# A change to a kernel

A Trainium2 kernel in Tile. Each change is traced through the code before it is run; then its result is given, and at the end why.

## The inputs

From the reference program:

~~~python
D_MODEL = 1024
BATCH = 1
SEQ = 512
DEPTH = 1
NSA_HEADS = 8
NSA_KV_HEADS = 2
NSA_GROUP = NSA_HEADS // NSA_KV_HEADS
NSA_HEAD_DIM = 128
CMP_BLOCK = 32
CMP_STRIDE = 16
CMP_HIDDEN = 256
SEL_BLOCK = 64
SEL_TOPK = 16
WINDOW = 512
NSA_Q_BLOCK = 64
MLA_HEADS = 8
MLA_Q_RANK = 384
MLA_KV_RANK = 256
MLA_NOPE_DIM = 128
MLA_ROPE_DIM = 64
MLA_QK_DIM = MLA_NOPE_DIM + MLA_ROPE_DIM
MLA_V_DIM = 128
MLA_Q_BLOCK = 128
D_FF = 2816
CONV_WIDTH = 3
ROPE_THETA = 10000.0
NORM_EPS = 1e-6
NEG_INF = -1e30
SEL_FORCE = 1e9
W_NSA_Q = NSA_HEADS * NSA_HEAD_DIM
W_NSA_KV = NSA_KV_HEADS * NSA_HEAD_DIM
IN_SPLITS = (W_NSA_Q,
             W_NSA_KV, W_NSA_KV,
             W_NSA_KV, W_NSA_KV,
             W_NSA_KV, W_NSA_KV,
             3 * NSA_HEADS,
             MLA_Q_RANK, MLA_KV_RANK,
             MLA_ROPE_DIM,
             2 * D_MODEL)
IN_WIDTH = sum(IN_SPLITS)
IN_OFFSETS = tuple(int(v) for v in np.cumsum(IN_SPLITS)[:-1])
~~~

The reference program's inputs, by name, type and shape:

~~~text
x: float32 [1, 512, 1024]
c: float32 [1, 1024]
w_ada: float32 [1, 1024, 6144]
b_ada: float32 [1, 6144]
attn_norm: float32 [1, 1024]
ffn_norm: float32 [1, 1024]
w_in: float32 [1, 1024, 5336]
nsa_q_norm: float32 [1, 128]
nsa_kc_norm: float32 [1, 128]
nsa_ks_norm: float32 [1, 128]
nsa_kw_norm: float32 [1, 128]
cmp_k_pe: float32 [1, 32, 128]
cmp_k_w1: float32 [1, 4096, 256]
cmp_k_w2: float32 [1, 256, 128]
cmp_v_pe: float32 [1, 32, 128]
cmp_v_w1: float32 [1, 4096, 256]
cmp_v_w2: float32 [1, 256, 128]
mla_cq_norm: float32 [1, 384]
mla_ckv_norm: float32 [1, 256]
w_uq: float32 [1, 384, 1536]
w_ukv: float32 [1, 256, 2048]
mla_q_norm: float32 [1, 192]
mla_k_norm: float32 [1, 192]
w_o: float32 [1, 1024, 1024]
w_up: float32 [1, 1024, 5632]
w_conv: float32 [1, 3, 5632]
b_conv: float32 [1, 5632]
w_down: float32 [1, 2816, 1024]
~~~

## The kernel

This version passes the check below. Parts that the changes do not touch are left out, as marked.

~~~python
from contextlib import ExitStack
import numpy as np
import concourse.bass as bass
import concourse.tile as tile
from concourse import mybir
from concourse._compat import with_exitstack
from concourse.masks import make_identity
F32 = mybir.dt.float32
F32R = mybir.dt.float32r
BF16 = mybir.dt.bfloat16
AF = mybir.ActivationFunctionType
ALU = mybir.AluOpType
AX = mybir.AxisListType
P = 128
S = 512
D = 1024
NT = S // P
KD = D // P
HD = 128
EPS = 1e-6
NEG = -1e30
DFF = 2816
NF = DFF // P
O_Q, O_KC, O_VC, O_KS, O_VS, O_KW, O_VW = 0, 1024, 1280, 1536, 1792, 2048, 2304
O_NG, O_CQ, O_CKV, O_KR, O_BG = 2560, 2584, 2968, 3224, 3288
QK = 192
TABW = 1793
RD = 64
XS = ((0, 0, 1, 1), (1, 1, 1, 1))
@with_exitstack
def tile_hybrid_layer(
    ctx: ExitStack,
    tc: tile.TileContext,
    x, w_ada, b_ada, w_in, cmp_k_w1, cmp_v_w1, w_uq, w_ukv, w_o, w_up, w_down,
    vec_a, vec_b, vec_c, row_cq, row_ckv, row_g, cmp_w2, tab, rope_c, rope_s,
    out,
    dbg=None,
):
    nc = tc.nc
    vec, act, pool, pe = nc.vector, nc.scalar, nc.gpsimd, nc.tensor
    dma = nc.sync.dma_start
    dma2 = nc.gpsimd.dma_start
    const = ctx.enter_context(tc.tile_pool(name="const", bufs=1))
    big = ctx.enter_context(tc.tile_pool(name="big", bufs=1))
    wp = ctx.enter_context(tc.tile_pool(name="wp", bufs=1))
    pj = ctx.enter_context(tc.tile_pool(name="pj", bufs=1))
    sm = ctx.enter_context(tc.tile_pool(name="sm", bufs=4))
    ps = ctx.enter_context(tc.tile_pool(name="ps", bufs=2, space=bass.MemoryType.PSUM))
    def dump(name, ap):
        if dbg is not None and name in dbg:
            dma2(dbg[name], ap)
    BANKS = {"S": 2, "T": 2, "O": 1, "G": 2, "F": 1}
    def bank(tag):
        return ps.tile([P, 512], F32, name="ps" + tag, tag=tag, bufs=BANKS[tag])
    BIG = {"hT": 16, "U": 8, "KV": 8, "cq": 10, "q": 4, "ml": 12}
    def slot(tag, name, dtype=F32):
        return big.tile([P, 512], dtype, name=name, tag=tag, bufs=BIG[tag])
    def f(ap):
        return ap.bitcast(F32)
    def split(hi, lo, src):
        act.activation(hi, src, AF.Copy)
        vec.tensor_sub(lo, src, f(hi))
    def mm(o, lhsT, rhs, start, stop):
        pe.matmul(o, lhsT, rhs, start=start, stop=stop, skip_group_check=True)
    def mm3(o, ah, al, bh, bl, start, stop):
        mm(o, ah, bh, start, False)
        mm(o, ah, bl, False, False)
        mm(o, al, bh, False, stop)
    def raw_unit():
        return wp.tile([P, 512], F32, name="wr", tag="wr", bufs=5)
    def load_w(segs, k0, kk, raw=None):
        n = sum(g[2] for g in segs)
        assert kk * n <= 512
        raw = raw_unit() if raw is None else raw
        wh = wp.tile([P, 512], F32R, name="wh", tag="wh", bufs=4)
        wl = wp.tile([P, 512], F32R, name="wl", tag="wl", bufs=4)
        rv, hv, lv = (a[:, :kk * n].rearrange("p (k n) -> p k n", k=kk) for a in (raw, wh, wl))
        at = 0
        for src, c0, m in segs:
            dma(rv[:, :, at:at + m],
                src[k0 * P:(k0 + kk) * P, c0:c0 + m].rearrange("(k p) n -> p k n", p=P))
            at += m
        split(wh[:, :kk * n], wl[:, :kk * n], raw[:, :kk * n])
        return hv, lv
    def gemv_step(acc, w, k, init):
        if k == 0 and init:
            vec.tensor_scalar(acc, w, csil[:, 0:1], None, op0=ALU.mult)
        else:
            vec.scalar_tensor_tensor(acc, w, csil[:, k:k + 1], acc, op0=ALU.mult, op1=ALU.add)
    def gemv(acc, c0, init, ks=range(KD)):
        for k in ks:
            w = raw_unit()
            dma(w, w_ada[k * P:(k + 1) * P, c0:c0 + 512])
            gemv_step(acc, w, k, init)
    def rstd(o, ss, n, shape):
        ms = sm.tile(list(shape), F32, name="ms", tag="ms")
        vec.tensor_scalar(ms, ss, 1.0 / n, EPS, op0=ALU.mult, op1=ALU.add)
        nh = neghalf[:shape[0]]
        nh = nh.to_broadcast(list(shape)) if len(shape) == 2 else nh.unsqueeze(2).to_broadcast(list(shape))
        pool.tensor_tensor(o, ms, nh, op=ALU.pow)
    ident = const.tile([P, P], F32, name="ident")
    make_identity(nc, ident)
    identb = const.tile([P, P], BF16, name="identb")
    vec.tensor_copy(identb, ident)
    neghalf = const.tile([P, 1], F32, name="neghalf")
    vec.memset(neghalf, -0.5)
    ones = const.tile([P, P], F32, name="ones")
    vec.memset(ones, 1.0)
    fold = const.tile([P, 64], F32, name="fold")
    vec.tensor_add(fold, ident[:, 0:64], ident[:, 64:128])
    colA = const.tile([P, 64], F32, name="colA")
    colB = const.tile([P, 76], F32, name="colB")
    gcol = const.tile([P, 1], F32, name="gcol")
    qcol = const.tile([P, 1], F32, name="qcol")
    csil = const.tile([P, KD], F32, name="csil")
    cw = const.tile([P, 4, 2 * NF], F32, name="cw")
    pe_t = colB[:, 12:76]
    mA = const.tile([P, KD], F32, name="mA")
    mS = const.tile([P, KD], F32, name="mS")
    fA = const.tile([P, KD], F32, name="fA")
    fS = const.tile([P, KD], F32, name="fS")
    maskb = const.tile([P, P], BF16, name="maskb")
    tabs = const.tile([P, TABW], F32, name="tabs")
    CT, ST = tabs[:, 0:512], tabs[:, 512:1024]
    mC = tabs[:, 1024:1280].rearrange("p (t d) -> p t d", t=NT)
    mSn = tabs[:, 1280:1536].rearrange("p (t d) -> p t d", t=NT)
    maskc = tabs[:, 1536:1664].rearrange("p (t n) -> p t n", t=NT)
    md, rowc = tabs[:, 1664:1792], tabs[:, 1792:1793]
    rowg = const.tile([P, 384], F32, name="rowg")
    g_mk, g_mq = rowg[:, 0:RD], rowg[:, RD:2 * RD]
    g_k = rowg[:, P:3 * P].rearrange("p (a d) -> p a d", a=2)
    gates = const.tile([P, 24, NT], F32, name="gates")
    krr = const.tile([P, NT, RD], F32, name="krr")
    krp = const.tile([P, NT, 2, RD], F32, name="krp")
    pool.memset(krp, 0.0)
    sskr = const.tile([P, NT], F32, name="sskr")
    kch = const.tile([P, 64], F32R, name="kch")
    kcl = const.tile([P, 64], F32R, name="kcl")
    vch = const.tile([32, 2, HD], F32R, name="vch")
    vcl = const.tile([32, 2, HD], F32R, name="vcl")
    hTh, hTl = [], []
    cqT, ckvT = [], []
    def gemm256(segs, post, lhs=None, side=None, per=0):
        lh, ll = lhs or (hTh, hTl)
        bs = [bank("G"), bank("G")]
        for u in range(4):
            wh, wl = load_w(segs, 2 * u, 2)
            for kk in range(2):
                k = 2 * u + kk
                for t in range(NT):
                    ts = slice(t * P, (t + 1) * P)
                    mm3(bs[t // 2][:, (t % 2) * 256:(t % 2 + 1) * 256], lh[k][:, ts], ll[k][:, ts],
                        wh[:, kk, :], wl[:, kk, :], t % 2 == 0 and k == 0, k == KD - 1)
            for _ in range(per):
                next(side, None)
        for th in range(2):
            post(th, bs[th])
    def rope_2x2(b, th, gain, m, name, C_t, S_t):
        qg = pj.tile([P, 512], F32, name=name, tag="qg")
        vec.tensor_mul(qg.rearrange("p (t e) -> p t e", t=m), b.rearrange("p (t e) -> p t e", t=m), gain)
        a1 = pj.tile([P, 512], F32, name="a1", tag="t1")
        a2 = pj.tile([P, 512], F32, name="a2", tag="t2")
        Cv = C_t[:, 2 * th:2 * th + 2, :].unsqueeze(2).to_broadcast([P, 2, 2, HD])
        vec.tensor_tensor(a1.rearrange("p (t h d) -> p t h d", t=2, h=2),
                          qg.rearrange("p (t h d) -> p t h d", t=2, h=2), Cv, op=ALU.mult)
        sv = S_t[:, 2 * th:2 * th + 2, :]
        vec.tensor_tensor(
            a2.rearrange("p (t h x d) -> p t h x d", t=2, h=2, x=2),
            bass.AP(tensor=qg.tensor, offset=qg.offset + 64,
                    ap=[qg.ap[0], [256, 2], [128, 2], [-64, 2], [1, 64]]),
            bass.AP(tensor=sv.tensor, offset=sv.offset, ap=[sv.ap[0], [HD, 2], [0, 2], [64, 2], [1, 64]]),
            op=ALU.mult)
        vec.tensor_add(a1, a1, a2)
        return a1
    def sumsq(b, dst):
        n = b.shape[-1]
        sq = pj.tile([P, QK], F32, name="sq", tag="sqs")
        act.activation(sq[:, 0:n], b, AF.Square, accum_out=dst)
    KV = {}
    def kv_group(g, s1=None, s2=None):
# ... lines 181 to 184 left out
        def post_k(th, b):
            if not tabl:
                for src in (rope_c, rope_s):
                    tt_ = raw_unit().rearrange("p (t d) -> p t d", t=NT)
                    dma(tt_, src)
                    tabl.append(tt_)
            s4 = sm.tile([P, 4], F32, name="s4")
            for i in range(4):
                sumsq(b[:, i * HD:(i + 1) * HD], s4[:, i:i + 1])
            r4 = sm.tile([P, 4], F32, name="r4")
            rstd(r4, s4, HD, [P, 4])
            gk = g_k.rearrange("p a d -> p (a d)")[:, None, :].to_broadcast([P, 2, 256])
            a = rope_2x2(b, th, gk, 2, "kg", tabl[0], tabl[1])
            kn = pj.tile([P, 512], F32, name="kn", tag="qg")
            vec.tensor_mul(kn.rearrange("p (a d) -> p a d", a=4), a.rearrange("p (a d) -> p a d", a=4),
                           r4.unsqueeze(2).to_broadcast([P, 4, HD]))
            tr = bank("F")
            for br in range(2):
# ... lines 203 to 205 left out
            for br in range(2):
                cs = slice(th * 256, (th + 1) * 256)
                split(Kt[br][0][:, cs], Kt[br][1][:, cs], tr[:, br * 256:(br + 1) * 256])
        gemm256([(w_in, O_KS + g * P, P), (w_in, O_KW + g * P, P)], post_k, None, s1, 4 if s1 else 0)
        V = []
        def post_v(th, b):
            vh, vl = slot("KV", f"Vh{th}", F32R), slot("KV", f"Vl{th}", F32R)
            split(vh, vl, b)
            V.append((vh, vl))
        gemm256([(w_in, O_VS + g * P, P), (w_in, O_VW + g * P, P)], post_v, None, s2, 4 if s2 else 0)
        KV[g] = (Kt, V)
    NQ = {}
    def q_head(h):
        b = bank("G")
        for u in range(2):
            wh, wl = load_w([(w_in, O_Q + h * P, P)], 4 * u, 4)
            for kk in range(4):
                k = 4 * u + kk
                mm3(b, wh[:, kk, :], wl[:, kk, :], hTh[k], hTl[k], k == 0, k == KD - 1)
        qg = pj.tile([P, 512], F32, name="qgT", tag="qg")
        act.activation(qg, b, AF.Copy, scale=qcol)
        sq = pj.tile([P, 512], F32, name="sqT", tag="t1")
        act.activation(sq, b, AF.Square)
        sb = bank("F")
        for t in range(NT):
            mm(sb[:, t:t + 1], sq[:, t * P:(t + 1) * P], ones[:, 0:1], True, True)
        rq = sm.tile([P, NT], F32, name="rq", tag="rq")
        rstd(rq, sb[:, 0:NT], HD, [P, NT])
        a2 = pj.tile([P, 512], F32, name="a2", tag="t2")
        vec.tensor_mul(a2[0:64, :], qg[64:128, :], ST[64:128, :])
        vec.tensor_mul(a2[64:128, :], qg[0:64, :], ST[0:64, :])
        a1 = pj.tile([P, 512], F32, name="a1", tag="t1")
        vec.tensor_mul(a1, qg, CT)
        vec.tensor_add(a1, a1, a2)
        qh, ql = slot("q", "qh", F32R), slot("q", "ql", F32R)
        split(qh, ql, a1)
        NQ[h] = (qh, ql, rq)
    MQ = {}
    def mla_q_pair(p):
# ... lines 245 to 247 left out
        ss = sm.tile([P, 2, NT], F32, name="ssm", tag="ssm")
        rq = sm.tile([P, 2, NT], F32, name="rm", tag="rm")
        sl = [load_w([(w_uq, p * 384, 384)], k, 1) for k in range(3)]
        for th in range(2):
            qn = pj.tile([P, 2, 2, HD], F32, name="qn", tag="qn")
            qr = pj.tile([P, 2, 2, RD], F32, name="qr", tag="qr")
            for tt in range(2):
# ... lines 255 to 257 left out
                for k in range(3):
                    wh, wl = sl[k]
                    mm3(b[:, 0:384], cqT[k][0][:, ts], cqT[k][1][:, ts], wh[:, 0, :], wl[:, 0, :],
                        k == 0, k == 2)
                bv = b[:, 0:384].rearrange("p (h e) -> p h e", h=2)
                for h in range(2):
                    sumsq(bv[:, h, :], ss[:, h, t:t + 1])
                act.activation(qn[:, tt], bv[:, :, 0:HD], AF.Copy)
                vec.tensor_mul(qr[:, tt], bv[:, :, HD:QK], g_mq[:, None, :].to_broadcast([P, 2, RD]))
            a1 = pj.tile([P, 512], F32, name="a1", tag="t1")
            a2 = pj.tile([P, 512], F32, name="a2", tag="t2")
            cv = mC[:, 2 * th:2 * th + 2, :].unsqueeze(2).to_broadcast([P, 2, 2, RD])
            vec.tensor_tensor(a1[:, 0:256].rearrange("p (t h d) -> p t h d", t=2, h=2), qr, cv, op=ALU.mult)
            sv = mSn[:, 2 * th:2 * th + 2, :]
            vec.tensor_tensor(
                a2[:, 0:256].rearrange("p (t h x d) -> p t h x d", t=2, h=2, x=2),
                bass.AP(tensor=qr.tensor, offset=qr.offset + 32,
                        ap=[qr.ap[0], [128, 2], [64, 2], [-32, 2], [1, 32]]),
                bass.AP(tensor=sv.tensor, offset=sv.offset, ap=[sv.ap[0], [RD, 2], [0, 2], [32, 2], [1, 32]]),
                op=ALU.mult)
            vec.tensor_add(a1[:, 0:256], a1[:, 0:256], a2[:, 0:256])
            cs = slice(th * 256, (th + 1) * 256)
            tr = bank("F")
            for h in range(2):
                for tt in range(2):
                    pe.transpose(tr[:, (h * 2 + tt) * P:(h * 2 + tt + 1) * P], qn[:, tt, h, :], ident)
            for h in range(2):
                tv = tr[:, h * 256:(h + 1) * 256]
                act.activation(qnh[h][:, cs], tv, AF.Copy, scale=gcol)
                vec.scalar_tensor_tensor(qnl[h][:, cs], tv, gcol, f(qnh[h][:, cs]), op0=ALU.mult, op1=ALU.subtract)
            tr = bank("F")
            for tt in range(2):
                pe.transpose(tr[:, tt * P:(tt + 1) * P], a1[:, tt * P:(tt + 1) * P], ident)
            split(qrh[:, cs], qrl[:, cs], tr[:, 0:256])
        rstd(rq.rearrange("p h t -> p (h t)"), ss.rearrange("p h t -> p (h t)"), QK, [P, 8])
        MQ[p] = (qnh, qnl, qrh, qrl, rq)
    MK = {}
    def mla_kv(h):
        knh, knl = slot("ml", "knh", F32R), slot("ml", "knl", F32R)
        krh, krl = slot("ml", "krh", F32R), slot("ml", "krl", F32R)
        vh, vl = slot("ml", "vh", F32R), slot("ml", "vl", F32R)
        wh, wl = load_w([(w_ukv, h * 256, 256)], 0, 2)
        kraw = pj.tile([P, NT, HD], F32, name="kraw", tag="qn")
        ss = sm.tile([P, NT], F32, name="ssk", tag="ssk")
        for th in range(2):
            b = bank("G")
            for tt in range(2):
                t = 2 * th + tt
                ts = slice(t * P, (t + 1) * P)
                for k in range(2):
                    mm3(b[:, tt * 256:(tt + 1) * 256], ckvT[k][0][:, ts], ckvT[k][1][:, ts], wh[:, k, :], wl[:, k, :],
                        tt == 0 and k == 0, k == 1)
            bv = b.rearrange("p (t e) -> p t e", t=2)
            t2 = slice(2 * th, 2 * th + 2)
# ... lines 312 to 314 left out
            v2 = slice(th * 256, (th + 1) * 256)
            split(vh[:, v2].rearrange("p (t d) -> p t d", t=2), vl[:, v2].rearrange("p (t d) -> p t d", t=2),
                  bv[:, :, HD:256])
        tot = sm.tile([P, NT], F32, name="tot", tag="tot")
        vec.tensor_add(tot, ss, sskr)
        rk = sm.tile([P, NT], F32, name="rk", tag="rk")
        rstd(rk, tot, QK, [P, NT])
        vec.tensor_mul(kraw, kraw, rk.unsqueeze(2).to_broadcast([P, NT, HD]))
        vec.tensor_mul(krp[:, :, h % 2, :], krr, rk.unsqueeze(2).to_broadcast([P, NT, RD]))
        tr = bank("F")
        for t in range(NT):
            pe.transpose(tr[:, t * P:(t + 1) * P], kraw[:, t, :], ident)
        split(knh, knl, tr)
        tr = bank("F")
        for t in range(NT):
            pe.transpose(tr[:, t * P:(t + 1) * P], krp[:, t].rearrange("p a d -> p (a d)"), ident)
        r0 = RD * (h % 2)
        split(krh[r0:r0 + RD, :], krl[r0:r0 + RD, :], tr[r0:r0 + RD, :])
        MK[h] = (knh, knl, krh, krl, vh, vl)
    with tc.tile_pool(name="p1", bufs=1) as p1:
        def p2k(name, dtype=F32):
            return p1.tile([P, 512], dtype, name=name, tag="p2k", bufs=8)
        xt = [[p2k(f"x{t}_{i}") for i in range(2)] for t in range(NT)]
        qs = [slot("q", f"qs{i}") for i in range(4)]
        rowsA = p1.tile([64, P], F32, name="rowsA")
        dma(rowsA, vec_a)
        for t in range(NT):
            for i in range(2):
                dma(xt[t][i], x[t * P:(t + 1) * P, i * 512:(i + 1) * 512])
        tr = bank("T")
        pe.transpose(tr[:, 0:64], rowsA, ident[0:64, 0:64])
        vec.tensor_copy(colA, tr[:, 0:64])
        cth = sm.tile([P, KD], F32, name="cth")
        act.activation(cth, colA[:, 0:8], AF.Tanh, scale=0.5)
        vec.scalar_tensor_tensor(csil, cth, 1.0, colA[:, 0:8], op0=ALU.add, op1=ALU.mult)
        vec.tensor_scalar(csil, csil, 0.5, None, op0=ALU.mult)
        ssh = sm.tile([P, NT, 2], F32, name="ssh")
        ssx = sm.tile([P, NT], F32, name="ssx")
        rsx = sm.tile([P, NT], F32, name="rsx")
        for t in range(NT):
            for i in range(2):
                scr = pj.tile([P, 512], F32, name="scr", tag="qg")
                act.activation(scr, xt[t][i], AF.Square, accum_out=ssh[:, t, i:i + 1])
            if t % 2:
                t2 = slice(t - 1, t + 1)
# ... lines 360 to 362 left out
        def x_half(i):
            for t in range(NT):
                if XS[i][t]:
                    act.activation(xt[t][i], xt[t][i], AF.Copy, scale=rsx[:, t:t + 1])
                else:
                    vec.tensor_scalar(xt[t][i], xt[t][i], rsx[:, t:t + 1], None, op0=ALU.mult)
            for k in range(4 * i, 4 * i + 4):
                tr = bank("T")
                for t in range(NT):
                    pe.transpose(tr[:, t * P:(t + 1) * P], xt[t][i][:, (k % 4) * P:(k % 4 + 1) * P], ident)
                xk = slot("KV", f"xnT{k}")
                act.activation(xk, tr, AF.Copy)
                xnT.append(xk)
        x_half(0)
        ACC = {}
        def mod_acc(j):
            if j % 2 == 0:
                acc = slot("U", "acc")
                for k in range(KD):
                    a = slot("ml", "ada")
                    dma(a.rearrange("p (s n) -> p s n", s=2),
                        w_ada[k * P:(k + 1) * P, 0:2 * D].rearrange("p (s n) -> p s n", s=2)[:, :, j * P:(j + 2) * P])
                    gemv_step(acc, a, k, True)
                for i in range(2):
                    ACC[j + i] = [acc[:, s * 256 + i * P:s * 256 + (i + 1) * P] for s in range(2)]
        def mod_cols(j):
            b = bank("T")
            for s in range(2):
                mm(b[:, s:s + 1], ACC[j][s], ones[:, 0:1], True, True)
            vec.tensor_add(mS[:, j:j + 1], b[:, 0:1], colA[:, 16 + j:17 + j])
            bp = sm.tile([P, 1], F32, name="bp")
            vec.scalar_tensor_tensor(bp, b[:, 1:2], 1.0, colA[:, 24 + j:25 + j], op0=ALU.add, op1=ALU.add)
            vec.tensor_mul(mA[:, j:j + 1], bp, colA[:, 8 + j:9 + j])
        rowsB = p1.tile([76, P], F32, name="rowsB")
        rows2, rows3 = qs[3][0:88, 256:384], qs[3][0:88, 384:512]
        gcq = qs[0][:, 0:384]
        gckv = qs[1][:, 0:256]
        w2kv = qs[2].rearrange("p (a d) -> p a d", a=4)
        late = [(rowsB, vec_b), (gcq, row_cq.to_broadcast([P, 384])), (tabs, tab),
                (gckv, row_ckv.to_broadcast([P, 256])), (rowg, row_g.to_broadcast([P, 384])),
                (w2kv, cmp_w2), (rows2, vec_c[0:88, :]), (rows3, vec_c[88:176, :])]
        def late_load(i):
            for dst, src in late[i:i + 1]:
                tc.keep_in_program_order(dma(dst, src))
        bA = [bank("G"), bank("G"), bank("S"), bank("S")]
        bF = [bank("O"), bank("F"), None]
        wk = {}
        def prep(k):
            mod_acc(k)
            mod_cols(k)
            wk[k] = (load_w([(w_in, O_NG, 408)], k, 1, slot("cq", "wr1")),
                     load_w([(w_in, O_KC, 384)], k, 1, slot("cq", "wr2")))
            late_load(k)
            h = pj.tile([P, 512], F32, name="h", tag="t1")
            act.activation(h, xnT[k], AF.Identity, scale=mA[:, k:k + 1], bias=mS[:, k:k + 1])
            hh, hl = slot("hT", f"hTh{k}", F32R), slot("hT", f"hTl{k}", F32R)
            split(hh, hl, h)
            hTh.append(hh)
            hTl.append(hl)
        prep(0)
        x_half(1)
        for k in range(KD):
            if k + 1 < KD:
                prep(k + 1)
            if k == 0:
                bF[2] = bank("T")
            hh, hl = hTh[k], hTl[k]
            (w1h, w1l), (w2h, w2l) = wk[k]
            st, sp = k == 0, k == KD - 1
            for t in range(NT):
                ts = slice(t * P, (t + 1) * P)
# ... lines 434 to 439 left out
        vec.tensor_copy(colB, tr[:, 0:76])
        vec.tensor_scalar(qcol, colB[:, 11:12], HD ** -0.5, None, op0=ALU.mult)
        vec.tensor_scalar(gcol, colB[:, 9:10], colB[:, 10:11], QK ** -0.5, op0=ALU.mult, op1=ALU.mult)
        gt = p1.tile([P, NT, 24], F32, name="gt")
        cqn, ckvn = [], []
        for t in range(NT):
            b = bA[t]
            act.activation(gt[:, t, :], b[:, 0:24], AF.Tanh, scale=0.5)
            s1 = sm.tile([P, 1], F32, name="s1")
            sq = pj.tile([P, 512], F32, name="sq", tag="t2")
            act.activation(sq[:, 0:384], b[:, 24:408], AF.Square, accum_out=s1)
            r1 = sm.tile([P, 1], F32, name="r1")
            rstd(r1, s1, 384, [P, 1])
            cn = slot("ml", f"cqn{t}")
            vec.scalar_tensor_tensor(cn[:, 0:384], b[:, 24:408], r1, gcq, op0=ALU.mult, op1=ALU.mult)
            cqn.append(cn)
        vec.tensor_scalar(gates.rearrange("p g t -> p t g"), gt, 0.5, 0.5, op0=ALU.mult, op1=ALU.add)
        for h in range(8):
            vec.tensor_mul(gates[:, 3 * h, 0:1], gates[:, 3 * h, 0:1], rowc)
        bB = [bank("G"), bank("G"), bank("S"), bank("S")]
        bV1 = bank("F")
        for k in range(KD):
            wh, wl = load_w([(w_in, O_CKV, 320), (w_in, O_VC + P, P)], k, 1)
            st, sp = k == 0, k == KD - 1
            for t in range(NT):
                ts = slice(t * P, (t + 1) * P)
                mm3(bB[t][:, 0:320], hTh[k][:, ts], hTl[k][:, ts], wh[:, 0, 0:320], wl[:, 0, 0:320], st, sp)
            mm3(bV1, wh[:, 0, 320:448], wl[:, 0, 320:448], hTh[k], hTl[k], st, sp)
        kc, vc = [], []
        for g in range(2):
            b = bF[g]
            a1 = pj.tile([P, 512], F32, name="a1", tag="t1")
            a2 = pj.tile([P, 512], F32, name="a2", tag="t2")
            vec.tensor_mul(a1, b, CT)
            vec.tensor_mul(a2[0:64, :], b[64:128, :], ST[64:128, :])
            vec.tensor_mul(a2[64:128, :], b[0:64, :], ST[0:64, :])
            o = slot("U", f"kc{g}")
            vec.tensor_add(o, a1, a2)
            kc.append(o)
        for g, b in enumerate((bF[2], bV1)):
            o = slot("U", f"vc{g}")
            act.activation(o, b, AF.Copy)
            vc.append(o)
        gkr = g_mk
        for t in range(NT):
            b = bB[t]
            s1 = sm.tile([P, 1], F32, name="s1")
            sq = pj.tile([P, 512], F32, name="sq", tag="t2")
            act.activation(sq[:, 0:256], b[:, 0:256], AF.Square, accum_out=s1)
            act.activation(sq[:, 256:320], b[:, 256:320], AF.Square, accum_out=sskr[:, t:t + 1])
            r1 = sm.tile([P, 1], F32, name="r1")
# ... lines 491 to 502 left out
        vec.tensor_add(krr, k1, k2)
        for src, nk, dst, nm in ((cqn, 3, cqT, "cqT"), (ckvn, 2, ckvT, "ckvT")):
            for k in range(nk):
                tr = bank("F")
                for t in range(NT):
                    pe.transpose(tr[:, t * P:(t + 1) * P], src[t][:, k * P:(k + 1) * P], ident)
                hh, hl = slot("cq", f"{nm}h{k}", F32R), slot("cq", f"{nm}l{k}", F32R)
                split(hh, hl, tr)
                dst.append((hh, hl))
        vec.tensor_scalar(g_mq, g_mq, QK ** -0.5, None, op0=ALU.mult)
        vec.tensor_copy(maskb, md)
        for i, rows in enumerate((rows2, rows3)):
            tr = bank("T")
            pe.transpose(tr[:, 0:88], rows, ident[0:88, 0:88])
            vec.tensor_copy(cw[:, 2 * i:2 * i + 2, :], tr[:, 0:88].rearrange("p (a b) -> p a b", a=2))
        def compress(src, off, w1, w2, done):
            H = bank("O")
            for b in range(2):
                n = 32 - b
                Xs = [p2k("X", F32R).rearrange("p (l m) -> p l m", l=4) for _ in range(4)]
                for g in range(2):
                    tmp = pj.tile([P, 512], F32, name="xtmp", tag="qn")
                    tv = tmp.rearrange("p (l n) -> p l n", l=16)
                    if b:
                        pool.memset(tv[:, :, 31:32], 0.0)
                    sv = src[g].rearrange("p (n l) -> p l n", l=16)[:, :, b:32]
                    pb = pe_t[:, off + 16 * b:off + 16 * b + 16].unsqueeze(2).to_broadcast([P, 16, n])
                    vec.tensor_add(tv[:, :, 0:n], sv, pb)
                    for h in range(4):
                        X = Xs[h]
                        split(X[:, :, g * 32:(g + 1) * 32], X[:, :, 64 + g * 32:64 + (g + 1) * 32],
                              tv[:, h * 4:(h + 1) * 4, :])
                for u in range(8):
                    wh, wl = load_w([(w1, 0, 256)], 16 * b + 2 * u, 2)
                    for l in range(2):
                        ll = 2 * u + l
                        X = Xs[ll // 4][:, ll % 4, :]
                        mm(H[:, 0:256], X, wh[:, l, :], b == 0 and ll == 0, False)
                        mm(H[:, 0:256], X, wl[:, l, :], False, b == 1 and ll == 15)
                    yield
            hs = pj.tile([P, 512], F32, name="hs", tag="qn")
            act.activation(hs[:, 0:256], H[:, 0:256], AF.Copy)
            ht = bank("T")
            for i in range(2):
                mm(ht[:, i * 64:(i + 1) * 64], hs[:, i * P:(i + 1) * P], fold, True, True)
            th = pj.tile([P, 512], F32, name="th", tag="kr")
            act.activation(th[:, 0:128], ht[:, 0:128], AF.Tanh, scale=0.5)
            vec.scalar_tensor_tensor(th[:, 128:256], th[:, 0:128], 1.0, ht[:, 0:128], op0=ALU.add, op1=ALU.mult)
            vec.tensor_scalar(th[:, 256:384], th[:, 128:256], 0.5, None, op0=ALU.mult)
            o = bank("T")
            for g in range(2):
                for i in range(2):
                    mm(o[0:32, g * P:(g + 1) * P], th[:, 256 + i * 64 + g * 32:256 + i * 64 + g * 32 + 32],
                       w2[:, i, :], i == 0, i == 1)
            done(o[0:32, 0:256].rearrange("p (g d) -> p g d", g=2))
        def done_k(o):
            sq = pj.tile([P, 512], F32, name="sqc", tag="qn")
            sqv = sq[0:32, 0:256].rearrange("p (g d) -> p g d", g=2)
            act.activation(sqv, o, AF.Square)
            s2 = sm.tile([32, 2], F32, name="s2c")
            vec.reduce_sum(s2, sqv, axis=AX.X)
            r2 = sm.tile([32, 2], F32, name="r2c")
            rstd(r2, s2, HD, [32, 2])
            kn = pj.tile([P, 512], F32, name="kcn", tag="kr")
            knv = kn[0:32, 0:256].rearrange("p (g d) -> p g d", g=2)
            vec.tensor_mul(knv, o, r2.unsqueeze(2).to_broadcast([32, 2, HD]))
            tr = bank("T")
            for g in range(2):
                pe.transpose(tr[:, g * 32:(g + 1) * 32], knv[:, g, :], ident[0:32, 0:32])
            kt = pj.tile([P, 512], F32, name="kct", tag="kr")
            vec.tensor_scalar(kt[:, 0:64], tr[:, 0:64], colB[:, 8:9], None, op0=ALU.mult)
            split(kch, kcl, kt[:, 0:64])
        def done_v(o):
            split(vch, vcl, o)
        ck = compress(kc, 0, cmp_k_w1, w2kv[:, 0:2, :], done_k)
        cv = compress(vc, 32, cmp_v_w1, w2kv[:, 2:4, :], done_v)
        kv_group(0, ck, cv)
        for _ in ck:
            pass
        for _ in cv:
# ... lines 583 to 589 left out
    def gate_acc(acc, c0, i):
        vec.memset(acc, 0.0)
        dma2(acc[0:1, :], b_ada[0:1, c0 + i * 512:c0 + (i + 1) * 512])
        gemv(acc, c0 + i * 512, False)
    def gate_out(row, acc, i):
        b = bank("F")
        mm(b, ones, acc, True, True)
        act.activation(row[:, i * 512:(i + 1) * 512], b, AF.Copy, scale=0.5)
    BG, UT = {}, {}
    q_head(0)
    with tc.tile_pool(name="p2", bufs=1) as p2:
        def bgate(i):
            b = bank("G")
            for u in range(2):
                wh, wl = load_w([(w_in, O_BG + i * P, P)], 4 * u, 4)
                for kk in range(4):
                    k = 4 * u + kk
                    mm3(b, wh[:, kk, :], wl[:, kk, :], hTh[k], hTl[k], k == 0, k == KD - 1)
            g = p2.tile([P, 512], F32, name="bg", tag="bg", bufs=2)
            act.activation(g, b, AF.Tanh, scale=0.5)
            BG[i] = g
        def pv(O, first, hf, PT, V):
            PTh, PTl = PT
            a = 2 * hf
            c0 = hf * 256
            for j in range(a + 2):
                vh, vl = V(j)
                if j <= a:
                    o, r = O[:, c0:c0 + 256], slice(j * 256, (j + 1) * 256)
                else:
                    o, r = O[:, c0 + P:c0 + 256], slice((a + 1) * 256, (a + 1) * 256 + P)
                mm3(o, vh, vl, PTh[:, r], PTl[:, r], first and j == 0, j == a + 1)
        def half(hf, qk, Kn, V, rq, gate, O, first):
            a = 2 * hf
            nt = ((a + 1) * P, (a + 2) * P)
            off = (0, nt[0])
            Pt = p2.tile([P, 896], F32, name="Pt", tag="Pt", bufs=2)
            nm = sm.tile([P, 2], F32, name="nm", tag="nm")
            Sb = []
            for x2 in range(2):
# ... lines 630 to 632 left out
                for e, (qh, ql, kh, kl) in enumerate(qk):
                    ts = slice(i * P, (i + 1) * P)
                    mm3(b[:, 0:n], qh[:, ts], ql[:, ts], kh[:, 0:n], kl[:, 0:n], e == 0, False)
                mm(b[:, n - P:n], identb, maskb, False, True)
                vec.tensor_reduce(nm[:, x2:x2 + 1], b[:, 0:n], axis=AX.X, op=ALU.max, negate=True)
                Sb.append(b)
            nb = sm.tile([P, 2], F32, name="nb", tag="nb")
            vec.tensor_mul(nb, nm, rq[:, a:a + 2])
            sums = sm.tile([P, 2], F32, name="sums", tag="sums")
            for x2 in range(2):
                i = a + x2
                act.activation(Pt[:, off[x2]:off[x2] + nt[x2]], Sb[x2][:, 0:nt[x2]], AF.Exp,
                               bias=nb[:, x2:x2 + 1], scale=rq[:, i:i + 1], accum_out=sums[:, x2:x2 + 1])
            r = sm.tile([P, 2], F32, name="r", tag="r")
            vec.reciprocal(r, sums)
            for x2 in range(2):
                v = Pt[:, off[x2]:off[x2] + nt[x2]]
                if gate is None:
                    vec.tensor_scalar(v, v, r[:, x2:x2 + 1], None, op0=ALU.mult)
                else:
                    vec.tensor_scalar(v, v, r[:, x2:x2 + 1], gate[:, a + x2:a + x2 + 1], op0=ALU.mult, op1=ALU.mult)
            blocks = []
            for j in range(a + 2):
                for x2 in range(2):
                    if j <= a + x2:
                        blocks.append(off[x2] + j * P)
            PTh = p2.tile([P, 896], F32R, name="PTh", tag="PTh", bufs=2)
            PTl = p2.tile([P, 896], F32R, name="PTl", tag="PTl", bufs=2)
            for b0 in range(0, len(blocks), 4):
# ... lines 662 to 665 left out
                cs = slice(b0 * P, (b0 + len(bl)) * P)
                split(PTh[:, cs], PTl[:, cs], tr[:, 0:len(bl) * P])
            pv(O, first, hf, (PTh, PTl), V)
        def cmp_lane(h, qh, ql, rq, O):
# ... lines 670 to 676 left out
            sc = sm.tile([P, NT, 32], F32, name="sc", tag="sc", bufs=1)
            vec.tensor_add(sc, bv, maskc)
            nm = sm.tile([P, NT], F32, name="nmc", tag="nmc")
            vec.tensor_reduce(nm, sc, axis=AX.X, op=ALU.max, negate=True)
            nb = sm.tile([P, NT], F32, name="nbc", tag="nbc")
            vec.tensor_mul(nb, nm, rq)
            sums = sm.tile([P, NT], F32, name="sumc", tag="sumc")
            pc = sm.tile([P, NT, 32], F32, name="pc", tag="pc", bufs=1)
# ... lines 685 to 687 left out
            r = sm.tile([P, NT], F32, name="rc", tag="rc")
            vec.reciprocal(r, sums)
            vec.tensor_mul(r, r, gates[:, 3 * h, :])
            vec.tensor_mul(pc, pc, r.unsqueeze(2).to_broadcast([P, NT, 32]))
            tr = bank("T")
            for i in range(NT):
                pe.transpose(tr[0:32, i * P:(i + 1) * P], pc[:, i, :], ident)
            pth = p2.tile([P, 896], F32R, name="pth", tag="PTh", bufs=2)[0:32, 0:512]
            ptl = p2.tile([P, 896], F32R, name="ptl", tag="PTl", bufs=2)[0:32, 0:512]
            split(pth, ptl, tr[0:32, :])
            mm3(O, vch[:, g, :], vcl[:, g, :], pth, ptl, True, False)
        def nsa_head(h):
            qh, ql, rq = NQ[h]
            Kt, V = KV[h // 4]
            O = bank("O")
            cmp_lane(h, qh, ql, rq, O)
            for hf in range(2):
                for br in range(2):
                    kh, kl = Kt[br]
                    def vf(j, br=br):
                        s = slice((j % 2) * 256 + br * P, (j % 2) * 256 + (br + 1) * P)
                        return V[j // 2][0][:, s], V[j // 2][1][:, s]
                    half(hf, [(qh, ql, kh, kl)], None, vf, rq, gates[:, 3 * h + 1 + br, :], O, False)
            return O
        def mla_head(h):
            qnh, qnl, qrh, qrl, rq = MQ[h // 2]
            knh, knl, krh, krl, vh, vl = MK[h]
            rs = slice(RD * (h % 2), RD * (h % 2) + RD)
            O = bank("O")
            for hf in range(2):
                half(hf, [(qnh[h % 2], qnl[h % 2], knh, knl), (qrh[rs], qrl[rs], krh[rs], krl[rs])], None,
                     lambda j: (vh[:, j * P:(j + 1) * P], vl[:, j * P:(j + 1) * P]), rq[:, h % 2, :], None, O,
                     hf == 0)
            return O
        def gemv_cols(acc, c0, dst, plus1):
            bcols = bank("F")
            for i in range(4):
                mm(bcols[:, i:i + 1], acc[:, i * P:(i + 1) * P], ones[:, 0:1], True, True)
            bc = colA[:, 16 + c0 // P:20 + c0 // P]
            if plus1:
                vec.scalar_tensor_tensor(dst, bcols[:, 0:4], 1.0, bc, op0=ALU.add, op1=ALU.add)
            else:
                vec.tensor_add(dst, bcols[:, 0:4], bc)
        def comb_a(h, Oa):
            u = slot("U", f"u{h}")
            vec.scalar_tensor_tensor(u, BG[h], 1.0, Oa, op0=ALU.add, op1=ALU.mult)
            return u
        def comb_b(h, u, Ob):
            t2 = pj.tile([P, 512], F32, name="c2", tag="kr")
            vec.scalar_tensor_tensor(t2, BG[8 + h], 1.0, Ob, op0=ALU.add, op1=ALU.mult)
            vec.tensor_add(u, u, t2)
            UT[h] = u
        ga = const.tile([P, D], F32, name="ga", tag="grow")
        for h in range(8):
# ... lines 742 to 746 left out
            bgate(h)
            if h < 7 and h != 3:
                q_head(h + 1)
            bgate(8 + h)
# ... lines 751 to 756 left out
            if h < 6:
                acc = p2.tile([P, 512], F32, name="acc2", tag="acc2")
                if h < 4:
                    c0, dst = ((3 * D, fS), (4 * D, fA))[h // 2]
                    c0 += (h % 2) * 512
                    gemv(acc, c0, True)
                    gemv_cols(acc, c0, dst[:, 4 * (h % 2):4 * (h % 2) + 4], h >= 2)
                else:
                    gate_acc(acc, 2 * D, h - 4)
# ... lines 766 to 769 left out
    with tc.tile_pool(name="p3", bufs=1) as p3:
        uh, ul = [], []
        for h in range(8):
            tg = "cq" if h < 5 else "KV"
            a, b = slot(tg, f"uh{h}", F32R), slot(tg, f"ul{h}", F32R)
            split(a, b, UT[h])
            uh.append(a)
            ul.append(b)
        x2 = p3.tile([P, NT, D], F32, name="x2")
        for t in range(NT):
            dma2(x2[:, t, :], x[t * P:(t + 1) * P, :])
        h2h = [slot("hT", f"h2h{k}", F32R) for k in range(KD)]
        h2l = [slot("hT", f"h2l{k}", F32R) for k in range(KD)]
        def norm2(th):
            xn = []
            for tt in range(2):
                t = 2 * th + tt
                hv = [p3.tile([P, 512], F32, name="xn", tag="xn", bufs=4) for _ in range(2)]
                s2 = sm.tile([P, 2], F32, name="s2")
                for i in range(2):
                    act.activation(hv[i], x2[:, t, i * 512:(i + 1) * 512], AF.Square, accum_out=s2[:, i:i + 1])
                s1 = sm.tile([P, 1], F32, name="s1")
                vec.tensor_add(s1, s2[:, 0:1], s2[:, 1:2])
                r1 = sm.tile([P, 1], F32, name="r1")
                rstd(r1, s1, D, [P, 1])
                for i in range(2):
                    vec.tensor_scalar(hv[i], x2[:, t, i * 512:(i + 1) * 512], r1, None, op0=ALU.mult)
                xn.append(hv)
            cs = slice(th * 256, (th + 1) * 256)
            for k2 in range(4):
# ... lines 800 to 804 left out
                hf = pj.tile([P, 512], F32, name="hf", tag="t2")
                for kk in range(2):
                    k = 2 * k2 + kk
                    hs = slice(kk * 256, (kk + 1) * 256)
                    vec.tensor_scalar(hf[:, hs], tr[:, hs], fA[:, k:k + 1], fS[:, k:k + 1], op0=ALU.mult, op1=ALU.add)
                    split(h2h[k][:, cs], h2l[k][:, cs], hf[:, hs])
        for th in range(2):
            for nb in range(4):
# ... lines 813 to 823 left out
                y = pj.tile([P, 512], F32, name="y", tag="t1")
# ... lines 825 to 832 left out
        gf = const.tile([P, D], F32, name="gf", tag="grow")
        for i in range(NF):
# ... lines 835 to 847 left out
            for half_, (b, ws) in enumerate(ff):
                j = half_ * NF + i
                v = p3.tile([P, 512], F32, name="cv", tag="xn", bufs=4)
# ... lines 851 to 856 left out
            th = pj.tile([P, 512], F32, name="sg", tag="t1")
# ... lines 858 to 862 left out
            else:
                ah = pj.tile([P, 512], F32R, name="axh", tag="qg")
                al = pj.tile([P, 512], F32R, name="axl", tag="kr")
            split(ah, al, th)
            aT.append((ah, al))
            if i in (4, 10):
                acc = p3.tile([P, 512], F32, name="acc3", tag="acc3")
                gate_acc(acc, 5 * D, i // 6)
                gate_out(gf, acc, i // 6)
        for nh in range(2):
# ... lines 873 to 880 left out
            for t in range(NT):
                y = pj.tile([P, 512], F32, name="yo", tag=("t1", "t2")[t % 2])
# ... lines 883 to 887 left out
    def cs(dim):
        half = dim // 2
        inv = (10000.0 ** (-np.arange(half, dtype=np.float64) * 2.0 / dim)).astype(np.float32)
        ang = (pos[:, None] * inv[None, :]).astype(np.float64)
        return np.cos(ang).astype(np.float32), np.sin(ang).astype(np.float32)
    def tok(a):
        return np.ascontiguousarray(a.reshape(NT, P, -1).transpose(1, 0, 2))
# ... lines 895 to 914 left out
_ORDER = ['x', 'w_ada', 'b_ada', 'w_in', 'cmp_k_w1', 'cmp_v_w1', 'w_uq', 'w_ukv', 'w_o', 'w_up', 'w_down',
# ... lines 916 to 918 left out
    def rows(*names):
        return np.concatenate([g[n].reshape(-1, P) for n in names], 0)
# ... lines 921 to 935 left out
def kernel(**inputs):
# ... lines 937 to 940 left out
    for name, a in _arrays(inputs).items():
        arrays[f"in_{name}_dram"] = a
        args.append(nc.dram_tensor(f"in_{name}_dram", a.shape, mybir.dt.from_np(a.dtype), kind="ExternalInput").ap())
    args.append(nc.dram_tensor("out_0_dram", (S, D), F32, kind="ExternalOutput").ap())
# ... lines 945 to 949 left out
~~~

## The check

Each version is built for the chip and then run in the instruction-level simulator with its race detector on. The run must end, and the outputs must be finite and agree with the reference within bounds. A version can fail by a data race, a semaphore race, a deadlock, NaN or inf, wrong values, a read of memory that it has not written, or a refusal by the build. The simulator fills memory that was never written with NaN and refuses most reads of bytes that still belong to an earlier tile. Tile gives a tile its slot at its first write; tiles of one tag take their slots in the order in which the code first writes them, while other ready work may be reordered; a deadlock over slots is found when the kernel is built.

## Change 1, to the kernel above

~~~diff
--- before.py
+++ after.py
@@ -26,6 +26,7 @@
 QK = 192
 TABW = 1793
 RD = 64
+LL = (0, 1, 1, 1, 2, 2, 2, 3, 3, 4, 5, 6, 7, 8, 8, 8, 8)
 XS = ((0, 0, 1, 1), (1, 1, 1, 1))
 @with_exitstack
 def tile_hybrid_layer(
@@ -108,6 +109,9 @@
     vec.memset(ones, 1.0)
     fold = const.tile([P, 64], F32, name="fold")
     vec.tensor_add(fold, ident[:, 0:64], ident[:, 64:128])
+    for g in range(2):
+        vec.tensor_scalar(fold[:, g * 32:g * 32 + 31], fold[:, g * 32:g * 32 + 31], fold[:, g * 32 + 31:g * 32 + 32], None,
+                          op0=ALU.add)
     colA = const.tile([P, 64], F32, name="colA")
     colB = const.tile([P, 76], F32, name="colB")
     gcol = const.tile([P, 1], F32, name="gcol")
@@ -332,9 +336,8 @@
         split(krh[r0:r0 + RD, :], krl[r0:r0 + RD, :], tr[r0:r0 + RD, :])
         MK[h] = (knh, knl, krh, krl, vh, vl)
     with tc.tile_pool(name="p1", bufs=1) as p1:
-        def p2k(name, dtype=F32):
-            return p1.tile([P, 512], dtype, name=name, tag="p2k", bufs=8)
-        xt = [[p2k(f"x{t}_{i}") for i in range(2)] for t in range(NT)]
+        x8 = [p1.tile([P, 4, 512], F32, name=f"x{t}", tag="x8", bufs=2) for t in range(2)]
+        xt = [[x8[t // 2][:, (t % 2) * 2 + i, :] for i in range(2)] for t in range(NT)]
         qs = [slot("q", f"qs{i}") for i in range(4)]
         rowsA = p1.tile([64, P], F32, name="rowsA")
         dma(rowsA, vec_a)
@@ -402,7 +405,7 @@
                 (gckv, row_ckv.to_broadcast([P, 256])), (rowg, row_g.to_broadcast([P, 384])),
                 (w2kv, cmp_w2), (rows2, vec_c[0:88, :]), (rows3, vec_c[88:176, :])]
         def late_load(i):
-            for dst, src in late[i:i + 1]:
+            for dst, src in late[LL[i]:LL[i + 1]]:
                 tc.keep_in_program_order(dma(dst, src))
         bA = [bank("G"), bank("G"), bank("S"), bank("S")]
         bF = [bank("O"), bank("F"), None]
@@ -460,6 +463,7 @@
         bV1 = bank("F")
         for k in range(KD):
             wh, wl = load_w([(w_in, O_CKV, 320), (w_in, O_VC + P, P)], k, 1)
+            late_load(KD + k)
             st, sp = k == 0, k == KD - 1
             for t in range(NT):
                 ts = slice(t * P, (t + 1) * P)
@@ -518,27 +522,19 @@
         def compress(src, off, w1, w2, done):
             H = bank("O")
             for b in range(2):
-                n = 32 - b
-                Xs = [p2k("X", F32R).rearrange("p (l m) -> p l m", l=4) for _ in range(4)]
+                X = p1.tile([P, 16, P], F32R, name="X", tag="x8", bufs=2)
                 for g in range(2):
-                    tmp = pj.tile([P, 512], F32, name="xtmp", tag="qn")
-                    tv = tmp.rearrange("p (l n) -> p l n", l=16)
-                    if b:
-                        pool.memset(tv[:, :, 31:32], 0.0)
-                    sv = src[g].rearrange("p (n l) -> p l n", l=16)[:, :, b:32]
-                    pb = pe_t[:, off + 16 * b:off + 16 * b + 16].unsqueeze(2).to_broadcast([P, 16, n])
-                    vec.tensor_add(tv[:, :, 0:n], sv, pb)
-                    for h in range(4):
-                        X = Xs[h]
-                        split(X[:, :, g * 32:(g + 1) * 32], X[:, :, 64 + g * 32:64 + (g + 1) * 32],
-                              tv[:, h * 4:(h + 1) * 4, :])
+                    sv = src[g].rearrange("p (n l) -> p l n", l=16)[:, :, b:b + 31]
+                    split(X[:, :, g * 32:g * 32 + 31], X[:, :, 64 + g * 32:64 + g * 32 + 31], sv)
+                pb = pe_t[:, off + 16 * b:off + 16 * b + 16].unsqueeze(2).to_broadcast([P, 16, 2])
+                xp = X.rearrange("p l (s g n) -> p l s g n", s=2, g=2)
+                split(xp[:, :, 0, :, 31], xp[:, :, 1, :, 31], pb)
                 for u in range(8):
                     wh, wl = load_w([(w1, 0, 256)], 16 * b + 2 * u, 2)
                     for l in range(2):
                         ll = 2 * u + l
-                        X = Xs[ll // 4][:, ll % 4, :]
-                        mm(H[:, 0:256], X, wh[:, l, :], b == 0 and ll == 0, False)
-                        mm(H[:, 0:256], X, wl[:, l, :], False, b == 1 and ll == 15)
+                        mm(H[:, 0:256], X[:, ll, :], wh[:, l, :], b == 0 and ll == 0, False)
+                        mm(H[:, 0:256], X[:, ll, :], wl[:, l, :], False, b == 1 and ll == 15)
                     yield
             hs = pj.tile([P, 512], F32, name="hs", tag="qn")
             act.activation(hs[:, 0:256], H[:, 0:256], AF.Copy)
~~~

### Trace

1. Hunks in order.
 - `LL`: a 17-entry host tuple.
 - `fold`: two in-place `tensor_scalar` adds on a const tile [128, 64].
 - `p2k` (8 slots × 2 KiB) becomes tag `x8`: two slots of [P, 4, 512] F32. `xt` becomes views of them.
 - `late_load(i)` slices `late[LL[i]:LL[i + 1]]`.
 - A new call `late_load(KD + k)` stands in the bB loop.
 - `compress`: one X [P, 16, 128] F32R per b. `xtmp` (tag "qn"), the memset and the add of `pe_t` are gone. Columns 31 and 63 (and 95, 127) now hold `pe_t`.

2. Space in p1. Before: 8 × 512 × 4 B = 16384 B. After: 2 × 4 × 512 × 4 B = 16384 B, and X is 16 × 128 × 4 = 8192 B, exactly one `x8` slot. No growth.

3. `LL` by hand. i=0: late[0:1], rowsB. i=1,2: empty. i=3: late[1:2], gcq. i=4,5: empty. i=6: late[2:3], tabs. i=7: late[3:3], empty. i=8: late[3], gckv. i=9: rowg. i=10: w2kv. i=11: rows2. i=12: rows3. i=13..15: late[8:8], empty. The last index read is LL[16]=8, in range. All eight entries are loaded once, in the old order.

4. Does any read now come before its load in program order? That would be a read of unwritten bytes.
 - rowsB: i=0, feeds `colB` after the prep loop.
 - gcq: i=3, read in the `cn` line after the prep loop.
 - tabs: i=6; its first printed read is `rowc` in the gates multiply, after prep(7), then CT and ST after the bB loop.
 - gckv: i=8, in the first trip of the bB loop. Its reader is in left-out lines 491 to 502, which come after that loop; lines 434 to 439 come before it but end in the `tr` that feeds `colB`.
 - rowg: i=9; `gkr = g_mk` and `g_mq` are used after the loop.
 - w2kv: passed to `compress` later. rows2 and rows3: transposed after the loop.
 Every printed read follows its load, and Tile builds the wait from that write.

5. Slots of tag "q". `qs` holds four tiles on four slots with no earlier user, so late loads into gckv, w2kv and rows2/rows3 wait for no release. Keeping these DMAs in program order beside `load_w` DMAs adds only waits on "wr" slots, which the earlier splits release. No cycle.

6. The `x8` generations. x8[0] and x8[1] are written by the x DMAs, then X in the order ck b=0, ck b=1, cv b=0, cv b=1. ck b=0 needs x8[0] released: its last readers are the transposes in `x_half(1)`, long before. cv b=0 needs ck b=0's X, whose last readers are the matmuls of u=7 in trip b=0, issued before ck's b=1. cv b=1 needs ck b=1's matmuls, which end at the 16th yield. `gemm256` steps `side` 4 × 4 = 16 times, so those matmuls are all emitted before cv starts. No later-coded reader holds a slot.

7. Bank "O" has one buffer: cv's H is written while ck's `hs` read is emitted only at `for _ in ck`. Could this now be a deadlock? That `hs` copy needs only ck's matmuls and the "qn" slot; ready work may be scheduled ahead of the blocked cv matmuls. The edit removes `xtmp` from "qn", so the copy of H has fewer predecessors: previously cv's xtmp tiles stood before `hs` in that tag. The edge set shrinks here.

8. Coverage of X. For g=0, columns 0..30 high and 64..94 low; for g=1, 32..62 and 96..126. `xp` with "(s g n)" gives s·64 + g·32 + n: `xp[:, :, 0, :, 31]` is 31 and 63, `xp[:, :, 1, :, 31]` is 95 and 127. All 128 columns are written for all 16 l, so no NaN reaches the stationary operand `X[:, ll, :]`.

9. Shapes. `sv` is [P, 16, 31] with slice b:b+31, that is 0..30 then 1..31 of 32. `pb` is [P, 16, 2] from an unsqueezed 16-column slice with off + 16b + 16 ≤ 64. `split` does an ACT Copy to F32R and a VectorE subtract through `f(hi)`, a same-size bitcast whose inner step is 32 elements. Everything is in SBUF from partition 0 and element-aligned, three dims per operand. The source may have step 0. Legal; the bitcast of a stepped view keeps 4-byte elements.

10. Arithmetic. H row m collects over b and l the high part times (wh + wl), row m+64 the low part. So row n ≤ 30 holds Σ src[16n + 16b + l]·w, and row 31 Σ pe·w. Old row n held Σ (src + pe)·w. The fold must supply row 31 to rows 0..30.

11. `fold` has ones at (m, m) and (m+64, m). After the add, for g=0 column j ≤ 30 gains column 31, ones at partitions 31 and 95; for g=1 column 32+j gains column 63, ones at 63 and 127. `ht = hs.T @ fold` then gives row j plus row 31, high and low both. Sum restored. Column 31 is not in the output range 0..30, so the pointer scalar is not overwritten by its own instruction, and for g=1 columns 32..62 likewise exclude 63. The add after the `tensor_add` on the same engine is a true dependency. The Trainium skill's VectorE page says the pipeline drain does not make such a same-engine read safe without a semaphore; Tile traces the RAW on the tile and emits one. The only printed reader of `fold` is this matmul.

12. Row 31 of each group: before, b=0 gave a partial block and b=1 zeros, not a real block (31 windows of 32 at stride 16 in 512), so it had to be masked by `maskc`. Now it is the pe term alone, finite, with EPS in `rstd`. `maskc` is built in left-out host lines, but the old value there was already meaningless.

13. `xt` views: `act.activation(xt[t][i], ...)` and `xt[t][i][:, a:b]` work on an AP [P, 512]. ACT and DVE write disjoint 2 KiB rows of one tile. Any surviving use of `p2k` would have to be in left-out lines; none is printed.

14. Weighing: loads, coverage, slots and algebra all close. The riskiest new access is the bias column written through `xp[:, :, s, :, 31]`, closed by the column count in step 8 and by the `fold` add that returns it to rows 0..30. The remaining doubt is a builder refusal over the stepped bitcast. The forecast is a pass.

Verdict before the run: it passes the check (chance of passing: 87 in 100).

### Result

The version passed the check.

## Why change 1 passed

A near version read memory that it had not written, or went out of bounds:

~~~text
RuntimeError: Attempt to read data for sbuf tensor tabs_97 (id: 22) accessed memory that's uninitialized
~~~

From that version to this one (the hunks that bear on the fault; 3 others are left out):

~~~diff
--- before.py
+++ after.py
@@ -27,5 +27,5 @@
 TABW = 1793
 RD = 64
-LL = (0, 0, 0, 0, 0, 0, 0, 1, 2, 4, 5, 6, 7, 8, 8, 8, 8)
+LL = (0, 1, 1, 1, 2, 2, 2, 3, 3, 4, 5, 6, 7, 8, 8, 8, 8)
 XS = ((0, 0, 1, 1), (1, 1, 1, 1))
 @with_exitstack
~~~

The place most easily broken is the order of the late loads. The multiply `vec.tensor_mul(gates[:, 3 * h, 0:1], gates[:, 3 * h, 0:1], rowc)` stands between the prep loop and the bB loop, and `rowc` is `tabs[:, 1792:1793]`. With this version's `LL`, `late_load(6)` takes `late[2:3]`, which is `(tabs, tab)`. The load is therefore coded inside `prep(6)`, before the multiply, and the multiply has a write to wait for.

In the near version `LL[6]` is 0, `LL[7]` is 1, `LL[8]` is 2 and `LL[9]` is 4. `late_load(6)` then loads rowsB, `late_load(7)` gcq, and only `late_load(8)` loads tabs, together with gckv. That call is `late_load(KD + k)` at k=0 in the bB loop, after the multiply. A read coded before its only write has no write to wait for. The message names `tabs_97` as uninitialized; the reader is likely this multiply, the first printed read of `tabs`, though the message does not name it.

The rule comes from the code and the message: each entry of `late` must be loaded at or before the call that precedes its first reader. The near version on a chip is not run; it would likely read stale SBUF bytes there.

The trace in hindsight. The forecast was right. Step 4 decided it: it placed the load of tabs at i=6 ahead of `rowc`, the order that the near version breaks. Step 3's table recounts correctly, with 17 entries and last index 16.

Step 5's "adds only waits on "wr" slots" covers the late loads it names, which stand in the bB loop, and not those in `prep`. The loads at i=0, 3 and 6 sit in `prep`, whose DMAs write `slot("cq", "wr1")`, `slot("cq", "wr2")` and `slot("ml", "ada")`; "wr" units serve the bB loop. Those slots are freed by the splits and `gemv_step`, so no cycle follows.

Step 12 rests on left-out lines for `maskc`, and step 4's gckv reader on left-out lines. The result settles the stepped-bitcast doubt and the "O" bank doubt in step 7.

To carry over. When a table of indices moves loads between two loops, write out which entry each call loads and compare it with the first reader of every destination, including narrow views such as `rowc` that sit between the loops.
